# Forward pass mixing windowed attention, gated recurrences and convolutional feed-forward layers

A Trainium2 kernel in raw Bass, and a series of changes to it. Each change is traced through the code, then its result is given.

Five engine programs run side by side and are ordered by named semaphores from `S`. `pe` transposes the token tiles into the four `pm` banks of PSUM, the vector and scalar engines copy them into `h`, and `norm_high` and `norm_low` split the scaled `h` into `act_hi` and `act_lo`. Each `gemm` runs eight steps per iteration: weights arrive in four `raw` slots, are split into `w_hi` and `w_lo`, and feed three matmuls per tile, with `landed`, `hi_done`, `split_done`, `used` and `bank_free` passing the slots and banks along. Generators such as `norm_side` and `even` are advanced once per step, so that norm and mixer work is interleaved with the projections. In the first iteration, `norm_side(0)` finishes the token transposes, sums squares for `rstd`, and loads and prepares the gate and convolution parameters.

## The inputs

The reference program's inputs, by name, type and shape:

~~~text
x: float32 [1, 256, 2048]
meta_tokens: float32 [16, 2048]
norm_mix: float32 [2, 2048]
norm_ffn: float32 [2, 2048]
ab_w_in: float32 [1, 2048, 6160]
ab_gate_bias: float32 [1, 16]
ab_q_gain: float32 [1, 128]
ab_k_gain: float32 [1, 128]
ab_rel_bias: float32 [1, 8, 15, 31]
ab_ml_gain: float32 [1, 1024]
ab_w_out: float32 [1, 2048, 2048]
c_w_in: float32 [1, 2048, 6176]
c_gate_up: float32 [1, 2, 16, 1024]
c_gate_bias: float32 [1, 2, 1024]
c_head_gain: float32 [1, 2048]
c_w_out: float32 [1, 2048, 2048]
ffn_w_up: float32 [2, 2048, 11264]
ffn_conv_w: float32 [2, 3, 11264]
ffn_conv_b: float32 [2, 11264]
ffn_w_down: float32 [2, 5632, 2048]
~~~

## The kernel

This version passes the check below. Parts that the changes do not touch are left out, as marked.

~~~python
import numpy as np
import concourse.bass as bass
from concourse import mybir
from contextlib import ExitStack
F32 = mybir.dt.float32
F32R = mybir.dt.float32r
BF16 = mybir.dt.bfloat16
U16 = mybir.dt.uint16
ALU = mybir.AluOpType
ACT = mybir.ActivationFunctionType
AX = mybir.AxisListType
P = 128
D = 2048
KT = D // P
SEQ, META = 256, 16
T = SEQ + META
Q0 = META - 2
TILES = [(0, META), (META, P), (META + P, P)]
EPS = 1e-6
GRID_W, WIN_W, WIN_H, ROWS = 64, 16, 8, SEQ // 64
NA_HEADS, ML_HEADS, GLA_HEADS = 8, 4, 4
NA_UNITS = 2 * NA_HEADS
NA_SCALE = 128 ** -0.5
ML_SCALE = 128 ** -0.5
GLA_SCALE = 256 ** -0.5
GLA_TAU = 16.0
D_FF = 5632
FT = D_FF // P
PARTS = [16, 14, 14]
RANK = 16
NEG = -1.0e30
AB_COLS, C_COLS = 48 * P, 48 * P
GATES, LRS = 16, 2 * RANK
V_MIX, V_FFN, V_ML, V_GLA, V_QG, V_KG, V_GB = 0, 32, 64, 72, 88, 89, 90
V_N = 106
LEVELS = [("in", H) for H in (1, 2, 4, 8, 16, 32, 64)] + [("edge", META), ("edge", META + P)]
NL = len(LEVELS)
class Chain:
    def __init__(self, eng, sem):
        self.eng, self.sem, self.n, self.off = eng, sem, 0, 0
    def link(self, ins):
        ins.then_inc(self.sem, 1)
        self.n += 1
        self.eng.wait_ge(self.sem, self.off + self.n)
# ... lines 45 to 48 left out
    def wait(self, n):
        self.eng.wait_ge(self.sem, self.off + n)
    def enter(self, rounds_before, per):
        self.off = rounds_before * per if per else 0
    def leave(self, rounds, per):
        self.off = 0
        self.n += (rounds - 1) * per
def build(nc, x, meta_tokens, norm_mix, norm_ffn, ab_w_in, ab_gate_bias, ab_q_gain, ab_k_gain,
# ... lines 57 to 59 left out
    state = {"it": 0, "gr": 0}
    def add(name, w, ks, iters, evac, row0=0, col0=0, x0=0, t0=0, **kw):
        ng = 8 // len(ks)
        gemms.append(dict(name=name, w=w, row0=row0, ks=ks, ng=ng, gs=len(ks), iters=iters, col0=col0, evac=evac,
                          x0=x0, t0=t0, it0=state["it"], gr0=state["gr"], **kw))
        state["it"] += iters
        state["gr"] += iters * ng
# ... lines 67 to 71 left out
    def ffn(layer, ready, up_t0, down_t0):
        f0 = 0
        for part, nt in enumerate(PARTS):
            add(f"up{layer}{part}", ffn_w_up[layer], full, nt // 2, "conv", col0=f0 * P, t0=up_t0,
                layer=layer, f0=f0, ready=ready)
            add(f"down{layer}{part}", ffn_w_down[layer], full if nt == 16 else [4, 4, 3, 3], 4, "resid",
                row0=f0, t0=down_t0, mid=True)
            f0 += nt
    ffn(0, 32, 0, 0)
    add("q_in", c_w_in[0], full, 2, "store", p0=0, ready=48, t0=Q0)
    add("k_in", c_w_in[0], full, 2, "store", col0=8 * P, p0=8, ready=48)
    add("v_in", c_w_in[0], full, 4, "v", col0=16 * P, ready=48)
    add("r_in", c_w_in[0], full, 4, "store", col0=32 * P, p0=32, ready=48, t0=Q0)
# ... lines 85 to 87 left out
    G = {g["name"]: g for g in gemms}
# ... lines 89 to 99 left out
    with ctx:
        place = {"at": 16512}
        def sb(name, shape, dt=F32, at=None):
            size = int(np.prod(shape[1:])) * (2 if dt in (BF16, U16) else 4)
            if at is None:
                at = place["at"]
                place["at"] = (at + size + 31) // 32 * 32
            assert at + size <= 229344, (name, at, size)
            return nc.alloc_sbuf_tensor_at(name, shape, dt, offset=at)
        h = sb("h", [P, KT, T])
        act_hi = sb("act_hi", [P, KT, T], F32R)
        act_lo = sb("act_lo", [P, KT, T], F32R)
        raw = sb("raw", [P, 4, 4 * 256])
        w_hi = sb("w_hi", [P, 4, 4 * 256], F32R)
        w_lo = sb("w_lo", [P, 4, 4 * 256], F32R)
        ident = sb("ident", [P, P])
        ones = sb("ones", [P, P])
        vec = sb("vec", [P, V_N])
        conv = sb("conv", [P, 2, 4, 2 * FT])
        tail_w = sb("tail_w", [P, KT, GATES + LRS])
        tail = sb("tail", [LRS, T])
        gate_b = sb("gate_b", [GATES, 1])
        eps = sb("eps", [P, 2])
        ntmp = sb("ntmp", [P, 4, T])
        rstd = sb("rstd", [P, T])
        zone = place["at"]
        TB = T * 4
        proj = sb("proj", [P, 48, T], at=zone)
        v_tok = sb("v_tok", [P, 3, D], at=zone + 48 * TB)
        M = zone + 48 * TB + 3 * D * 4
        row_c = sb("row_c", [ML_HEADS, 2, T], at=M)
        row_f = sb("row_f", [ML_HEADS, 2, T], at=M + 2 * TB)
# ... lines 132 to 141 left out
        SW = META + 2 * P + P + META
# ... lines 143 to 161 left out
        ge = sb("ge", [P, 2, T], at=zone + 40 * TB)
        gl_e = sb("gl_e", [P, 2, 2, 2, T], at=M)
        at_t = sb("at_t", [P, 2, 2, T], at=M + 8 * TB)
        at_m = sb("at_m", [META, 2, T], at=M + 12 * TB)
        lmask = sb("lmask", [P, 7, P], BF16, at=M + 14 * TB)
        MT = max(PARTS)
        g_hi = sb("g_hi", [P, MT, T], F32R, at=zone)
        g_lo = sb("g_lo", [P, MT, T], F32R, at=zone + MT * TB)
        acc = sb("acc", [P, 2, 2, T], at=zone + 2 * MT * TB)
        sg = sb("sg", [P, 2, T], at=zone + (2 * MT + 4) * TB)
        gp = sb("gp", [P, 2, T], at=zone + (2 * MT + 6) * TB)
        un = sb("un", [P, 2, 2, T], at=zone + (2 * MT + 8) * TB)
        sq = sb("sq", [P, KT, T], at=zone + 48 * TB)
        tok = sb("tok", [P, 3, D], at=zone)
        stage = sb("stage", [P, 9, P], at=M)
        ostage = sb("ostage", [P, 2, D], at=zone + 48 * TB)
        ps = ctx.enter_context(nc.psum_tensor("ps", [P, 8, 512], F32))
        pm = [ps[:, 4 + b, :] for b in range(4)]
        names = {}
        def S(name):
            if name not in names:
                names[name] = ctx.enter_context(nc.semaphore(name))
            return names[name]
        landed = [S(f"weights_landed{j}") for j in range(4)]
        all_sems = """const_done param_in conv_in tail_in c_tail_in meta_in gup_in hi_done split_done used bank_free u_ready conv_mid gates_done
            silu_done mid_done mid_split act_chain dve_chain pool_chain xT_done h_dve h_act par_done par_evac
            sq_ready sq_added ss_ready rt_ready rs_ready x_hi act_ready n_ready tail_scaled tail_done tail_evac
            vt_done vt_copied qk_sq qk_ss qk_rt qk_ready bias_ready
            na_scores na_biased na_max na_exp na_norm na_ptdone na_ptcopied na_pv na_stored mask_done
            nm_scores nm_max nm_exp nm_norm nm_ptdone nm_ptcopied
            ml_sel ml_c ml_cbk ml_ln ml_nm ml_en ml_cols ml_colc ml_cb ml_scores ml_x_done ml_w_done ml_pn ml_used
            ml_ptdone ml_ptcopied ml_pv ml_stored ml_made po_sq po_ss po_rt po_gate
# ... lines 194 to 197 left out
        def bcast(ap, n, at=1):
            dims = [list(v) for v in ap.ap]
            dims.insert(at, [0, n])
            return bass.AP(ap.tensor, ap.offset, dims)
        def strided(ap, dims):
            return bass.AP(ap.tensor, ap.offset, [list(ap.ap[0])] + dims)
        units = [(hd, l) for hd in range(GLA_HEADS) for l in [None] + list(range(NL))]
        UH = 1 + NL
# ... lines 206 to 232 left out
        def o_tile(n):
            hd, e = n // 4, n % 4
            return proj[:, (2 * hd + e) if e < 2 else (8 + 2 * hd + e - 2), :]
        E_ML, E_NA = list(range(32, 40)), list(range(16, 24))
        GL_TICKS = 80
        UNITS_AT = [([u - 1] if units[u - 1][1] is None else []) + [u] for u in level_units]
        GL_VT = {4 * (k + 1): (2 * k, 2 * k + 1) for k in range(8)}
        WEIGH = {9: 0, 10: 1, 11: 2, 13: 3, 18: 4, 19: 5, 21: 6, 22: 7, 27: 8, 29: 9, 30: 10, 31: 11,
                 36: 12, 37: 13, 38: 14, 39: 15}
        SQUARE = {14: 0, 23: 1, 34: 2, 41: 3}
        SILU = {42: 0, 48: 1, 56: 2, 64: 3}
        MAKE = {t0 + k: n0 + k for t0, n0 in ((44, 0), (50, 4), (57, 8), (65, 12)) for k in range(4)}
        HIGH = {61: range(0, 4), 62: range(4, 8), 66: (8, 9), 67: (10, 11), 69: (12, 13), 70: (14, 15)}
        def before(t, table):
            return sum((len(v) if isinstance(v, tuple) else 1) for q, v in table.items() if q < t)
        NORM_V = [V_MIX, V_FFN, V_MIX + KT, V_FFN + KT]
        NORM_READY = [0, 32, 48, 80]
        NORM_EARLY = [0, 8, 12, 8]
        NORM_BEFORE = [None, "na_out", "down02", "gl_out1"]
        VT_COL = [1024 + P * n for n in range(8)] + [P * n for n in range(8)] + [P * n for n in range(16)]
        EVEN_TICKS = 72
        EVEN_VT = {2: ((0, 2), (1, 3)), 3: ((2, 2), (3, 3)), 4: ((4, 2),), 5: ((5, 3),), 6: ((6, 2),), 7: ((7, 3),),
# ... lines 255 to 260 left out
        Y_SPLIT = {53: range(0, 4), 54: range(4, 8)}
# ... lines 262 to 267 left out
        def advance(side):
            next(side, None)
        def finish(side):
            for _ in side:
                pass
# ... lines 273 to 308 left out
        def _(pool):
# ... lines 310 to 350 left out
            for l in range(7):
                H = LEVELS[l][1]
# ... lines 353 to 380 left out
        def _(act):
            chain = Chain(act, S("act_chain"))
            A = nc.scalar.activation
# ... lines 384 to 397 left out
            def load_more(q):
                if q == 0:
                    act.dma_start(gate_b[:, :], ab_gate_bias.rearrange("a g -> g a")).then_inc(S("tail_in"), 16)
                    load_tail(ab_w_in[0], AB_COLS, GATES, 0, "tail_in")
                elif q < 4:
                    for m in range(3 * q - 3, min(3 * q, 8)):
                        load_conv(m)
                else:
                    load_tail(c_w_in[0], C_COLS, LRS, GATES, "c_tail_in")
            def hi(g, it, s):
                n = it + g["it0"]
                kc = g["ks"][s % g["gs"]]
                act.wait_ge(landed[s % 4], n * 32 + 16 * (s // 4 + 1))
                act.wait_ge(S("used"), n * 8 + (s - 3))
                A(w_hi[:, s % 4, 0:kc * 256], raw[:, s % 4, 0:kc * 256], ACT.Copy).then_inc(S("hi_done"), 1)
            def evac(g, i, grp):
                if g["evac"] != "conv":
                    return
                c = i + g["c0"]
                o0 = META if g["t0"] else 0
                if grp == 0 and not (isinstance(c, int) and c == 0):
                    act.wait_ge(S("mid_done"), c * 2)
                act.wait_ge(S("u_ready"), c * 2 + (grp + 1))
                for m in range(2):
                    mt = i * 2 + (grp * FT + g["f0"] + m)
                    ins = A(acc[:, grp, m, o0:T], un[:, grp, m, o0:T], ACT.Identity,
                            bias=conv[:, g["layer"], 3, bass.ds(mt, 1)], scale=conv[:, g["layer"], 1, bass.ds(mt, 1)])
                ins.then_inc(S("conv_mid"), 1)
                if grp == 1:
                    act.wait_ge(S("gates_done"), c + 1)
                    A(sg[:, :, o0:T], acc[:, 0, :, o0:T], ACT.Silu).then_inc(S("silu_done"), 1)
            def gemm(g, first=None, beside=None, last_beside=None):
                def body(i, nxt, ni, side=None, late=False):
                    for s in range(8):
                        if side:
                            advance(side)
                        if s + 3 < 8:
                            hi(g, i, s + 3)
                        elif nxt:
                            hi(nxt, ni, s + 3 - 8)
                        if late:
                            if s >= 6:
                                evac(g, i, s - 6)
                        elif s % g["gs"] == g["gs"] - 1:
                            evac(g, i, s // g["gs"])
                last, start = g["iters"] - 1, 0
                if first:
                    body(0, g, 1, first, late=True)
                    finish(first)
                    start = 1
                if beside:
                    for i in range(start, last):
                        body(i, g, i + 1, beside)
                else:
                    with act.Fori(start, last) as i:
                        body(i, g, i + 1)
                body(last, g["next"], 0, beside or last_beside)
            def norm_high(n, k):
                v0 = NORM_V[n]
                if n:
                    act.wait_ge(S("bank_free"), 2 + G[NORM_BEFORE[n]]["gr0"] + k // 2 + 1)
                A(act_hi[:, k, :], h[:, k, :], ACT.Copy, scale=vec[:, v0 + k:v0 + k + 1]).then_inc(S("x_hi"), 1)
            def norm_early(n):
                for k in range(0, NORM_EARLY[n], 2):
                    norm_high(n, k)
                    norm_high(n, k + 1)
                    yield
            def norm(n):
                g = G[NORM_BEFORE[n]]
                act.wait_ge(S("used"), 8 * (g["it0"] + g["iters"]))
                for k in range(NORM_EARLY[n], KT):
                    norm_high(n, k)
            def norm_side(n):
                for q in range(4):
                    if n == 0:
                        act.wait_ge(S("h_dve"), q + 1)
                        act.wait_ge(S("h_act"), q + 1)
                    A(sq[:, 4 * q:4 * q + 4, :], h[:, 4 * q:4 * q + 4, :], ACT.Square).then_inc(S("sq_ready"), 1)
                    if n == 0:
                        load_more(q)
                    yield
                if n == 0:
                    load_more(4)
                yield
                act.wait_ge(S("ss_ready"), n + 1)
                A(rstd[:, :], pm[0][:, 0:T], ACT.Sqrt, bias=eps[:, 0:1], scale=1.0 / D).then_inc(S("rt_ready"), 1)
                yield
                if n == 0:
                    yield
                    act.wait_ge(S("par_done"), 2)
                    flat = conv[:, :, :, :].rearrange("p a b c -> p (a b c)")
                    A(flat[:, 0:440], pm[2][:, 0:440], ACT.Copy)
                    A(flat[:, 440:704], pm[3][:, 0:264], ACT.Copy).then_inc(S("par_evac"), 1)
                    yield
            def vt_copy(n, b):
                act.wait_ge(S("vt_done"), n + 1)
                c = VT_COL[n]
                A(v_tok[0:META, 0, c:c + P], pm[b][0:META, 2 * P:3 * P], ACT.Copy)
                A(v_tok[:, 1:3, c:c + P], strided(pm[b], [[P, 2], [1, P]]), ACT.Copy).then_inc(S("vt_copied"), 1)
            def load_bias(n):
                hd, qt = n // 2, n % 2
# ... lines 499 to 506 left out
            def even():
                M_ = ML_HEADS
                for t in range(EVEN_TICKS):
# ... lines 510 to 522 left out
                    if t == 5:
                        act.wait_ge(S("ml_cols"), 1)
                        A(cols[:, 1:3, :, :, :].rearrange("p a b c d -> p (a b c d)"), pm[0][:, 16:48], ACT.Copy)
                        A(cols[0:META, 0, :, :, :].rearrange("p b c d -> p (b c d)"), pm[0][0:META, 0:16],
                          ACT.Copy).then_inc(S("ml_colc"), 1)
                    hd = at_tick(t, CB0 + 1, 1, M_)
                    if hd is not None:
# ... lines 530 to 582 left out
                    if t == META0 + 2:
                        act.wait_ge(S("nm_ptdone"), 1)
                        A(na_mt[:, :, :], pm[3][0:META, P:2 * P], ACT.Copy).then_inc(S("nm_ptcopied"), 1)
                        act.wait_ge(S("nm_ptcopied"), 1)
                    n = at_tick(t, NA0 + 3, 1, NA_UNITS)
                    if n is not None:
# ... lines 589 to 596 left out
                        A(pt[:, hd % 2, :, t0:t0 + P], strided(pm[2][:, P - 1:P], [[P, 2], [-1, P]]),
                          ACT.Copy).then_inc(S("na_ptcopied"), 1)
                    hd = at_tick(t, NA0 + 5, 2, NA_HEADS)
                    if hd is not None:
                        act.wait_ge(S("na_pv"), hd + 1)
                        if hd >= 4:
                            act.wait_ge(S("act_ready"), 24 + hd - 3)
                        A(ntmp[:, hd % 4, :], pm[3][:, 0:T], ACT.Copy).then_inc(S("na_stored"), 1)
                        act.wait_ge(S("na_stored"), hd + 1)
                        A(act_hi[:, 8 + hd, :], ntmp[:, hd % 4, :], ACT.Copy).then_inc(S("x_hi"), 1)
                    n = at_tick(t, NA0 + 1, 1, NA_UNITS)
                    if n is not None:
# ... lines 609 to 615 left out
                    for k in Y_SPLIT.get(t, ()):
                        act.wait_ge(S("used"), 8 * (G["ml_out"]["it0"] - 1) + 5 + k // 4)
                        act.wait_ge(S("ml_made"), k + 1)
                        A(act_hi[:, k, :], y_ml[:, k, :], ACT.Copy).then_inc(S("x_hi"), 1)
                    yield
            act.wait_ge(S("const_done"), 3)
            A(rstd[:, 0:1], ones[:, 0:1], ACT.Copy)
            act.wait_ge(S("par_done"), 1)
            A(vec[:, :], ps[:, 2, 0:V_N], ACT.Copy).then_inc(S("par_evac"), 1)
            act.wait_ge(S("par_evac"), 1)
            for k in range(KT):
                if k % 4 == 0:
                    act.wait_ge(S("h_dve"), k // 4 + 1)
                if k % 4 == 2:
                    act.wait_ge(S("xT_done"), k + 2)
                    A(h[:, k:k + 2, :], ps[:, 6:8, 0:T], ACT.Copy).then_inc(S("h_act"), 1)
                    act.wait_ge(S("h_act"), k // 4 + 1)
                norm_high(0, k)
                if k % 4 == 3 and k < 12:
                    s = k // 4
                    act.wait_ge(landed[s], 16)
                    A(w_hi[:, s, :], raw[:, s, :], ACT.Copy).then_inc(S("hi_done"), 1)
            mixers = even()
            gemm(G["ml_in"], first=norm_side(0), last_beside=mixers)
            gemm(G["na_in"], beside=mixers)
            gemm(G["ml_out"], beside=mixers)
            finish(mixers)
            gemm(G["na_out"], last_beside=norm_early(1))
# ... lines 644 to 653 left out
            def gates_side():
                yield from norm_side(2)
                yield
                act.wait_ge(S("gup_in"), 1)
                for j in range(2):
                    act.dma_start(gup[RANK * j:RANK * (j + 1), j, :], c_gate_up[0, j]).then_inc(S("gup_in"), 16)
                yield
            def decays():
# ... lines 662 to 677 left out
            def gla():
                for t in range(GL_TICKS):
                    for n in GL_VT.get(t - 1, ()):
                        vt_copy(16 + n, 2 + n % 2)
                    if t - 1 in WEIGH:
                        n = WEIGH[t - 1]
                        act.wait_ge(S("gl_pv"), n + 1)
                        A(o_tile(n)[:, Q0:T], pm[2 + n % 2][:, Q0:T], ACT.Copy).then_inc(S("gl_stored"), 1)
                    if t in SILU:
                        hd = SILU[t]
# ... lines 688 to 702 left out
                    for v in ((0, 1) if t == 0 else (t + 1,)):
                        if v < len(level_units):
# ... lines 705 to 707 left out
                            e = gl_e[:, v % 2, :, :, t0:t1]
                            A(e, e, ACT.Exp, scale=1.0 / GLA_TAU).then_inc(S("gl_exp"), 1)
                    for k in HIGH.get(t, ()):
                        high(k)
                    yield
            def high(k):
                act.wait_ge(S("n_ready"), k + 1)
                act.wait_ge(S("used"), 8 * (G["gl_out0"]["it0"] - 1) + 5 + k // 4)
                A(act_hi[:, k, Q0:T], o_tile(k)[:, Q0:T], ACT.Copy).then_inc(S("x_hi"), 1)
            decay = decays()
            gemm(G["q_in"], first=gates_side(), beside=decay)
# ... lines 719 to 727 left out
            def ending():
                for t in range(8 * 4 + 6):
                    for b in range(2):
                        q = at_tick(t, 8 + 2 + 2 * b, 8, 4)
                        if q is not None:
                            n = 2 * q + b
                            act.wait_ge(S("out_done"), n + 1)
                            A(ostage[:, b, 512 * q:512 * (q + 1)], pm[n % 4][:, :], ACT.Copy).then_inc(S("out_evac"), 1)
                    yield
            end = ending()
# ... lines 738 to 740 left out
        def _(dve):
            chain = Chain(dve, S("dve_chain"))
            V = nc.vector
            link = chain.link
            V.memset(ones[:, :], 1.0).then_inc(S("const_done"), 1)
            V.memset(eps[:, 0:1], EPS)
            V.memset(eps[:, 1:2], EPS / GLA_SCALE ** 2).then_inc(S("const_done"), 1)
            dve.sem_inc(S("bank_free"), 2)
            def lo(g, it, s):
                kc = g["ks"][s % g["gs"]]
                dve.wait_ge(S("hi_done"), (it + g["it0"]) * 8 + (s + 1))
                V.tensor_tensor(w_lo[:, s % 4, 0:kc * 256], raw[:, s % 4, 0:kc * 256],
                                w_hi[:, s % 4, 0:kc * 256].bitcast(F32), ALU.subtract).then_inc(S("split_done"), 1)
            def evac(g, i, grp):
                n = i + g["it0"]
                pair = grp % 2
                t0 = g["t0"]
                banks = ps[:, 2 * pair:2 * pair + 2, 0:T - t0]
                dve.wait_ge(S("used"), n * 8 + g["gs"] * (grp + 1))
                if g["evac"] == "resid":
                    hh = h[:, bass.ds(i * (2 * g["ng"]) + 2 * grp, 2), t0:T]
                    V.tensor_tensor(hh, banks, hh, ALU.add).then_inc(S("bank_free"), 1)
                    return
                rs = bcast(rstd[:, t0:T], 2)
                if g["evac"] == "v":
                    gi = g["ng"] * i + grp
                    if gi >= 2:
                        dve.wait_ge(S("vt_done"), 16 + 2 * gi - 2)
                    V.tensor_tensor(ntmp[:, 2 * (gi % 2):2 * (gi % 2) + 2, :], banks, rs, ALU.mult).then_inc(S("bank_free"), 1)
                    return
                if g["evac"] == "store":
                    o = proj[:, bass.ds(i * 4 + (g["p0"] + 2 * grp), 2), t0:T]
                    V.tensor_tensor(o, banks, rs, ALU.mult).then_inc(S("bank_free"), 1)
                    return
                c = i + g["c0"]
                o0 = META if t0 else 0
                b1 = max(o0, 1)
                V.tensor_tensor(un[:, grp, :, t0:T], banks, rs, ALU.mult).then_inc(S("u_ready"), 1)
                dve.wait_ge(S("u_ready"), c * 2 + (grp + 1))
                dve.sem_inc(S("bank_free"), 1)
                dve.wait_ge(S("conv_mid"), c * 2 + (grp + 1))
                wt = [conv[:, g["layer"], tap, :] for tap in range(4)]
                mt = [i * 2 + (grp * FT + g["f0"] + m) for m in range(2)]
                before = []
                for m in range(2):
                    before.append(chain.mark(V.scalar_tensor_tensor(
                        acc[:, grp, m, b1:T], un[:, grp, m, b1 - 1:T - 1], wt[0][:, bass.ds(mt[m], 1)],
                        acc[:, grp, m, b1:T], ALU.mult, ALU.add)))
                for m in range(2):
                    chain.wait(before[m])
                    ins = V.scalar_tensor_tensor(acc[:, grp, m, o0:T - 1], un[:, grp, m, o0 + 1:T],
                                                 wt[2][:, bass.ds(mt[m], 1)], acc[:, grp, m, o0:T - 1], ALU.mult, ALU.add)
                if grp == 0:
                    ins.then_inc(S("gates_done"), 1)
                    dve.wait_ge(S("gates_done"), c + 1)
                    return
                link(ins)
                dve.wait_ge(S("silu_done"), c + 1)
                for m in range(2):
                    V.tensor_tensor(gp[:, m, o0:T], sg[:, m, o0:T], acc[:, 1, m, o0:T], ALU.mult).then_inc(S("mid_done"), 1)
                high = []
                for m in range(2):
                    dve.wait_ge(S("mid_done"), c * 2 + (m + 1))
                    high.append(chain.mark(V.tensor_copy(g_hi[:, bass.ds(i * 2 + m, 1), o0:T], gp[:, m:m + 1, o0:T])))
                for m in range(2):
                    k = bass.ds(i * 2 + m, 1)
                    chain.wait(high[m])
                    ins = V.tensor_tensor(g_lo[:, k, o0:T], gp[:, m:m + 1, o0:T], g_hi[:, k, o0:T].bitcast(F32), ALU.subtract)
                ins.then_inc(S("mid_split"), 1)
                dve.wait_ge(S("mid_split"), c + 1)
            def gemm(g, first=None, beside=None, last_beside=None):
                per = 7 if g["evac"] == "conv" else 0
                def body(i, nxt, ni, side=None, late=False):
                    for s in range(8):
                        if side:
                            advance(side)
                        if s + 3 < 8:
                            lo(g, i, s + 3)
                        elif nxt:
                            lo(nxt, ni, s + 3 - 8)
                        if late:
                            if s >= 6:
                                evac(g, i, s - 6)
                        elif s % g["gs"] == g["gs"] - 1:
                            evac(g, i, s // g["gs"])
                last, start = g["iters"] - 1, 0
                if first:
                    body(0, g, 1, first, late=True)
                    finish(first)
                    start = 1
                if beside:
                    for i in range(start, last):
                        body(i, g, i + 1, beside)
                else:
                    n0 = chain.n
                    with dve.Fori(start, last) as i:
                        chain.enter(i - start, per)
                        body(i, g, i + 1)
                    assert chain.n - n0 == per, (chain.n - n0, per)
                    chain.leave(last - start, per)
                body(last, g["next"], 0, beside or last_beside)
            def norm_low(n, k):
                v0, base = NORM_V[n], NORM_READY[n]
                dve.wait_ge(S("x_hi"), base + k + 1)
                V.scalar_tensor_tensor(act_lo[:, k, :], h[:, k, :], vec[:, v0 + k:v0 + k + 1], act_hi[:, k, :].bitcast(F32),
                                       ALU.mult, ALU.subtract).then_inc(S("act_ready"), 1)
            def norm_early(n):
                for k in range(0, NORM_EARLY[n], 2):
                    norm_low(n, k)
                    norm_low(n, k + 1)
                    yield
# ... lines 852 to 854 left out
            def norm_side(n):
                for t in range(5):
                    if t == (4 if n == 0 else 1) and n in (0, 2):
                        o, w = (0, GATES) if n == 0 else (GATES, LRS)
                        if n == 0:
                            dve.wait_ge(S("tail_in"), 32)
                        else:
                            dve.wait_ge(S("c_tail_in"), 16)
                        V.tensor_tensor(tail_w[:, :, o:o + w], tail_w[:, :, o:o + w],
                                        bcast(vec[:, NORM_V[n]:NORM_V[n] + KT], w, 2), ALU.mult).then_inc(S("tail_scaled"), 1)
                    yield
                dve.wait_ge(S("rt_ready"), n + 1)
                V.reciprocal(rstd[:, :], rstd[:, :]).then_inc(S("rs_ready"), 1)
                dve.wait_ge(S("rs_ready"), n + 1)
                yield
                if n in (0, 2):
                    w = GATES if n == 0 else LRS
                    dve.wait_ge(S("tail_done"), n // 2 + 1)
                    ins = V.tensor_tensor(tail[0:w, :], pm[1][0:w, 0:T], rstd[0:w, :], ALU.mult)
                    if n == 0:
                        link(ins)
                        ins = V.tensor_scalar(tail[0:w, :], tail[0:w, :], gate_b[:, :], None, ALU.add)
                    ins.then_inc(S("tail_evac"), 1)
                    yield
# ... lines 879 to 952 left out
            def even():
                one = bass.AP(ones, 0, [[P, ML_HEADS], [0, T]])
                for t in range(EVEN_TICKS):
                    if t == 2:
                        dve.wait_ge(S("ml_ln"), 1)
                        link(V.scalar_tensor_tensor(row_l[:, :, :], row_f[:, :, :], 0.0, row_l[:, :, :], ALU.min, ALU.subtract))
                        V.tensor_tensor_scan(turn(row_b, 0), one, turn(row_l, 0), 0.0, ALU.mult, ALU.add)
                        link(V.tensor_tensor_scan(turn(row_b, 1), one, turn(row_l, 1), 0.0, ALU.mult, ALU.add))
                        V.tensor_tensor(row_c[:, :, :], row_c[:, :, :], row_b[:, :, :], ALU.subtract).then_inc(S("ml_c"), 1)
                        dve.wait_ge(S("ml_c"), 1)
                    if t == 3:
                        V.tensor_tensor_scan(turn(row_m, 0), one, turn(row_c, 0), 0.0, ALU.mult, ALU.max)
                        link(V.tensor_tensor_scan(turn(row_m, 1), one, turn(row_c, 1), 0.0, ALU.mult, ALU.max))
                        link(V.scalar_tensor_tensor(row_l[:, :, :], row_b[:, :, :], -1.0, row_m[:, :, :], ALU.mult, ALU.subtract))
                        V.tensor_scalar(row_m[:, :, :], row_m[:, :, :], -1.0, None, ALU.mult).then_inc(S("ml_nm"), 1)
                    if t == MIX0:
                        dve.wait_ge(S("ml_colc"), 1)
                        dve.wait_ge(S("mask_done"), 2)
                    u = at_tick(t, MIX0 + 1, UNIT, 3 * ML_HEADS)
                    if u is not None:
                        mix_p(u)
                    u = at_tick(t, MIX0, UNIT, 3 * ML_HEADS)
                    if u is not None:
                        mix_x(u)
                    hd = at_tick(t, MIX0 + 12, PER_HEAD, ML_HEADS)
                    if hd is not None:
                        dve.wait_ge(S("po_rt"), hd + 1)
                        link(V.reciprocal(e_rr[:, :], e_rr[:, :]))
                        for k in (2 * hd, 2 * hd + 1):
                            link(V.scalar_tensor_tensor(y_ml[:, k, :], y_ml[:, k, :], vec[:, V_ML + k:V_ML + k + 1], e_rr[:, :],
                                                        ALU.mult, ALU.mult))
                            dve.wait_ge(S("po_gate"), hd + 1)
                            V.tensor_tensor(y_ml[:, k, :], y_ml[:, k, :], proj[:, 40 + k, :], ALU.mult).then_inc(S("ml_made"), 1)
                    k = at_tick(t, QK0 + 2, 2, NA_HEADS)
                    if k is not None:
                        normed_q(k)
                    k = at_tick(t, QK0 + 3, 2, NA_HEADS)
                    if k is not None:
                        normed_k(k)
                    if t == META0 + 1:
                        meta_queries()
                    n = at_tick(t, NA0 + 1, 1, NA_UNITS)
                    if n is not None:
                        soft_a(n)
                        soft_b(n)
                    for k in Y_SPLIT.get(t, ()):
                        dve.wait_ge(S("x_hi"), KT + k + 1)
                        V.tensor_tensor(act_lo[:, k, :], y_ml[:, k, :], act_hi[:, k, :].bitcast(F32),
                                        ALU.subtract).then_inc(S("act_ready"), 1)
                    hd = at_tick(t, NA0 + 5, 2, NA_HEADS)
                    if hd is not None:
                        low(hd)
                    yield
# ... lines 1006 to 1089 left out
                link(V.scalar_tensor_tensor(o, o, vec[:, V_GLA + k:V_GLA + k + 1], rr, ALU.mult, ALU.mult))
                V.tensor_tensor(o, o, proj[:, 32 + k, Q0:T], ALU.mult).then_inc(S("n_ready"), 1)
            def low_gla(k):
                dve.wait_ge(S("x_hi"), 64 + k + 1)
                V.tensor_tensor(act_lo[:, k, Q0:T], o_tile(k)[:, Q0:T], act_hi[:, k, Q0:T].bitcast(F32),
                                ALU.subtract).then_inc(S("act_ready"), 1)
            def fill_h(k):
                dve.wait_ge(S("xT_done"), k + 2)
                V.tensor_copy(h[:, k:k + 2, :], ps[:, 4:6, 0:T]).then_inc(S("h_dve"), 1)
            fill_h(0)
            for k in range(KT):
                if k % 4 == 0:
                    if k >= 8:
                        fill_h(k)
                    dve.wait_ge(S("h_dve"), k // 4 + 1)
                if k == 0:
                    dve.wait_ge(S("par_evac"), 1)
                if k % 4 == 2:
                    dve.wait_ge(S("h_act"), k // 4 + 1)
                norm_low(0, k)
                if k == 3:
                    fill_h(4)
                if k % 4 == 3 and k < 12:
                    lo(gemms[0], 0, k // 4)
            mixers = even()
            gemm(G["ml_in"], first=norm_side(0), last_beside=mixers)
            gemm(G["na_in"], beside=mixers)
            gemm(G["ml_out"], beside=mixers)
# ... lines 1118 to 1139 left out
            ffn_stage(1, 3)
            gemm(G["down12"])
        @block.tensor
        def _(pe):
            mm = nc.tensor.matmul
            tr = nc.tensor.transpose
            def gemm(g, first=None, beside=None, last_beside=None):
                mid = g.get("mid")
                xh, xl = (g_hi, g_lo) if mid else (act_hi, act_lo)
                t0 = g["t0"]
                def body(i, side=None):
                    n = i + g["it0"]
                    for s in range(8):
                        grp, c = s // g["gs"], s % g["gs"]
                        kc, k0 = g["ks"][c], sum(g["ks"][:c])
                        if c == 0:
                            pe.wait_ge(S("bank_free"), i * g["ng"] + (g["gr0"] + grp + 1))
                        if grp == 0:
                            if mid:
                                pe.wait_ge(S("mid_split"), g["c0"] + (k0 + kc + 1) // 2)
                            else:
                                pe.wait_ge(S("act_ready"), g["ready"] + k0 + kc)
                        pe.wait_ge(S("split_done"), n * 8 + (s + 1))
                        for m in range(2):
                            o = ps[:, 2 * (grp % 2) + m, 0:T - t0]
                            for k in range(kc):
                                kk = g["x0"] + k0 + k
                                w0 = k * 256 + m * P
                                wh, wl = w_hi[:, s % 4, w0:w0 + P], w_lo[:, s % 4, w0:w0 + P]
                                end = c == g["gs"] - 1 and k == kc - 1
                                mm(o, wh, xh[:, kk, t0:T], start=(c == 0 and k == 0), stop=False)
                                mm(o, wh, xl[:, kk, t0:T], start=False, stop=False)
                                ins = mm(o, wl, xh[:, kk, t0:T], start=False, stop=end)
                        ins.then_inc(S("used"), 1)
                        if side:
                            advance(side)
                start = 0
                if first:
                    body(0, first)
                    finish(first)
                    start = 1
                last = g["iters"] - 1
                if beside:
                    for i in range(start, last):
                        body(i, beside)
                else:
                    with pe.Fori(start, last) as i:
                        body(i)
                body(last, beside or last_beside)
            def turn_in(k):
                pe.wait_ge(S(f"tok_in{k // 4}"), 16)
                if k == 0:
                    pe.wait_ge(S("meta_in"), 16)
                if k >= 4:
                    pe.wait_ge(S("h_dve" if k % 4 < 2 else "h_act"), k // 4)
                for tt, (t0, tn) in enumerate(TILES):
                    ins = tr(pm[k % 4][:, t0:t0 + tn], tok[0:tn, tt, k * P:(k + 1) * P], ident[0:tn, 0:tn])
                ins.then_inc(S("xT_done"), 1)
            def norm_side(n):
                for t in range(4):
                    if n == 0 and t < 2:
                        for k in range(8 + 4 * t, 12 + 4 * t):
                            turn_in(k)
                    yield
                if n == 0:
                    pe.wait_ge(S("h_dve"), 4)
                    pe.wait_ge(S("h_act"), 4)
                pe.wait_ge(S("sq_added"), 3 * n + 3)
                for k in range(4):
                    ins = mm(pm[0][:, 0:T], ones[:, :], sq[:, k, :], start=(k == 0), stop=(k == 3))
                ins.then_inc(S("ss_ready"), 1)
                yield
                if n in (0, 2):
                    o, w = (0, GATES) if n == 0 else (GATES, LRS)
                    pe.wait_ge(S("tail_scaled"), n // 2 + 1)
                    for k in range(KT):
                        ins = mm(pm[1][0:w, 0:T], tail_w[:, k, o:o + w], h[:, k, :], start=(k == 0), stop=(k == KT - 1))
                    ins.then_inc(S("tail_done"), 1)
                    yield
                if n == 0:
                    pe.wait_ge(S("conv_in"), 16 * 8)
                    for j in range(8):
                        b = pm[2] if j < 5 else pm[3]
                        ins = tr(b[:, 88 * (j % 5):88 * (j % 5 + 1)], stage[0:88, j, :], ident[0:88, 0:88])
                    ins.then_inc(S("par_done"), 1)
                    yield
            def vt(n, src, b):
                tr(pm[b][0:META, 2 * P:3 * P], src[:, 0:META], ident[:, :])
                tr(pm[b][:, 0:P], src[:, META:META + P], ident[:, :])
                tr(pm[b][:, P:2 * P], src[:, META + P:T], ident[:, :]).then_inc(S("vt_done"), 1)
            def weigh(o, v0, ptt, ptm):
                mm(o, v_tok[0:META, 0, v0:v0 + P], ptm, start=True, stop=False)
# ... lines 1232 to 1377 left out
            def gla():
                pe.wait_ge(S("bank_free"), 2 + G["v_in"]["gr0"])
                pe.wait_ge(S("gu_x"), 8)
                for t in range(GL_TICKS):
# ... lines 1382 to 1387 left out
                    for n in GL_VT.get(t, ()):
                        pe.wait_ge(S("bank_free"), 2 + G["v_in"]["gr0"] + n // 2 + 1)
                        vt(16 + n, ntmp[:, n % 4, :], 2 + n % 2)
                    if t in WEIGH:
# ... lines 1392 to 1403 left out
            def unit(u):
# ... lines 1405 to 1408 left out
                if l is None:
                    L, R = proj[:, 8 + 2 * hd:10 + 2 * hd, :], proj[:, 2 * hd:2 * hd + 2, :]
                    kind, H = "in", 1
                else:
# ... lines 1413 to 1415 left out
                    L, R = gl_e[:, v % 2, 1], gl_e[:, v % 2, 0]
# ... lines 1417 to 1428 left out
                    ins = gram(b[:, 2 * P:3 * P + META], META + P, P, 0, META + P, L, R)
                ins.then_inc(S("gl_g"), 1)
            pe.wait_ge(S("const_done"), 3)
            for k in range(8):
                if k == 2:
                    pe.wait_ge(S("param_in"), 16 * 7)
                    tr(ps[:, 2, 0:V_N], stage[0:V_N, 8, :], ident[0:V_N, 0:V_N]).then_inc(S("par_done"), 1)
                turn_in(k)
            mixers = even()
            gemm(G["ml_in"], first=norm_side(0), last_beside=mixers)
            gemm(G["na_in"], beside=mixers)
            gemm(G["ml_out"], beside=mixers)
            finish(mixers)
# ... lines 1442 to 1461 left out
            def ending():
                for t in range(8 * 4 + 6):
                    for b in range(2):
                        q = at_tick(t, 8 + 1 + 2 * b, 8, 4)
                        if q is not None:
                            n, t0 = 2 * q + b, TILES[1 + b][0]
                            pe.wait_ge(S("bank_free"), 2 + G["down12"]["gr0"] + 2 * (q + 1))
                            if n >= 4:
                                pe.wait_ge(S("out_evac"), n - 3)
# ... lines 1471 to 1477 left out
_INS = ["x", "meta_tokens", "norm_mix", "norm_ffn", "ab_w_in", "ab_gate_bias", "ab_q_gain", "ab_k_gain",
        "ab_rel_bias", "ab_ml_gain", "ab_w_out", "c_w_in", "c_gate_up", "c_gate_bias", "c_head_gain",
        "c_w_out", "ffn_w_up", "ffn_conv_w", "ffn_conv_b", "ffn_w_down"]
def kernel(**inputs):
# ... lines 1482 to 1487 left out
    for name in _INS:
        v = _np.ascontiguousarray(inputs[name])
        arrays[f"in_{name}"] = v
        args.append(nc.dram_tensor(f"in_{name}", v.shape, _mybir.dt.from_np(v.dtype), kind="ExternalInput").ap())
    args.append(nc.dram_tensor("out_y", (1, SEQ, D), _mybir.dt.float32, kind="ExternalOutput").ap())
# ... lines 1493 to 1496 left out
~~~

## The check

Each version is built for the chip and then run in the instruction-level simulator with its race detector on. The run must end, and the outputs must be finite and agree with the reference within bounds. A version can fail by a data race (a PSUM bank conflict among them), a semaphore race, a deadlock, NaN or inf, wrong values, a read of memory that it has not written, or a refusal by the build. The simulator fills memory that was never written with NaN and refuses most reads of bytes that still belong to an earlier tile.

## Change 1, to the kernel above

~~~diff
--- before.py
+++ after.py
@@ -1093,22 +1093,16 @@
                 dve.wait_ge(S("x_hi"), 64 + k + 1)
                 V.tensor_tensor(act_lo[:, k, Q0:T], o_tile(k)[:, Q0:T], act_hi[:, k, Q0:T].bitcast(F32),
                                 ALU.subtract).then_inc(S("act_ready"), 1)
-            def fill_h(k):
-                dve.wait_ge(S("xT_done"), k + 2)
-                V.tensor_copy(h[:, k:k + 2, :], ps[:, 4:6, 0:T]).then_inc(S("h_dve"), 1)
-            fill_h(0)
             for k in range(KT):
                 if k % 4 == 0:
-                    if k >= 8:
-                        fill_h(k)
+                    dve.wait_ge(S("xT_done"), k + 2)
+                    V.tensor_copy(h[:, k:k + 2, :], ps[:, 4:6, 0:T]).then_inc(S("h_dve"), 1)
                     dve.wait_ge(S("h_dve"), k // 4 + 1)
                 if k == 0:
                     dve.wait_ge(S("par_evac"), 1)
                 if k % 4 == 2:
                     dve.wait_ge(S("h_act"), k // 4 + 1)
                 norm_low(0, k)
-                if k == 3:
-                    fill_h(4)
                 if k % 4 == 3 and k < 12:
                     lo(gemms[0], 0, k // 4)
             mixers = even()
@@ -1202,6 +1196,7 @@
                             turn_in(k)
                     yield
                 if n == 0:
+                    pe.wait_ge(S("x_hi"), KT)
                     pe.wait_ge(S("h_dve"), 4)
                     pe.wait_ge(S("h_act"), 4)
                 pe.wait_ge(S("sq_added"), 3 * n + 3)
~~~

The change removes `fill_h`, makes each `h_dve` copy at the top of its own group of four in the vector engine's startup loop, and adds a wait on `x_hi` for `KT` in `pe`'s `norm_side`. Two things are to be checked: whether `x_hi` can reach `KT` without work that `pe` issues after that wait, and whether each later `h_dve` copy depends on nothing that itself waits for it.

`x_hi` rises once per `norm_high(0, k)` in the scalar engine's startup loop, so `KT` = 16 needs k = 15. That loop waits for `h_dve` up to 4, `xT_done` up to 16 and `landed[0]` to `landed[2]`. In `pe`, `norm_side` yields four times before the new wait: `turn_in(8)` to `turn_in(11)` run at t = 0 and `turn_in(12)` to `turn_in(15)` at t = 1. All 16 transposes are in front of the wait. `pe` has also passed `split_done` 3 there, which needs `hi_done` 3 and with it those three `landed` waits. Nothing issued after the wait feeds `x_hi`.

The copies at k = 4, 8 and 12 wait for `xT_done` 6, 10 and 14. The transposes `turn_in(5)`, `turn_in(9)` and `turn_in(13)` wait for `h_dve` 1, 2 and 3, each the copy before. The vector engine reaches the copies through `lo`, which wants `hi_done` 1, 2 and 3; the scalar engine posts these at k = 3, 7 and 11, ahead of its own waits for `h_dve` 2, 3 and 4. No copy waits on its own consumer.

Verdict: it passes the check.

Result: the version passed the check.

## Change 2, on top of change 1

~~~diff
--- before.py
+++ after.py
@@ -35,6 +35,7 @@
 V_N = 106
 LEVELS = [("in", H) for H in (1, 2, 4, 8, 16, 32, 64)] + [("edge", META), ("edge", META + P)]
 NL = len(LEVELS)
+PAR0 = 288
 class Chain:
     def __init__(self, eng, sem):
         self.eng, self.sem, self.n, self.off = eng, sem, 0, 0
@@ -454,8 +455,7 @@
                 body(last, g["next"], 0, beside or last_beside)
             def norm_high(n, k):
                 v0 = NORM_V[n]
-                if n:
-                    act.wait_ge(S("bank_free"), 2 + G[NORM_BEFORE[n]]["gr0"] + k // 2 + 1)
+                act.wait_ge(S("bank_free"), 2 + G[NORM_BEFORE[n]]["gr0"] + k // 2 + 1)
                 A(act_hi[:, k, :], h[:, k, :], ACT.Copy, scale=vec[:, v0 + k:v0 + k + 1]).then_inc(S("x_hi"), 1)
             def norm_early(n):
                 for k in range(0, NORM_EARLY[n], 2):
@@ -621,20 +621,17 @@
             act.wait_ge(S("const_done"), 3)
             A(rstd[:, 0:1], ones[:, 0:1], ACT.Copy)
             act.wait_ge(S("par_done"), 1)
-            A(vec[:, :], ps[:, 2, 0:V_N], ACT.Copy).then_inc(S("par_evac"), 1)
+            A(vec[:, :], pm[0][:, PAR0:PAR0 + V_N], ACT.Copy).then_inc(S("par_evac"), 1)
             act.wait_ge(S("par_evac"), 1)
             for k in range(KT):
-                if k % 4 == 0:
-                    act.wait_ge(S("h_dve"), k // 4 + 1)
-                if k % 4 == 2:
-                    act.wait_ge(S("xT_done"), k + 2)
-                    A(h[:, k:k + 2, :], ps[:, 6:8, 0:T], ACT.Copy).then_inc(S("h_act"), 1)
-                    act.wait_ge(S("h_act"), k // 4 + 1)
-                norm_high(0, k)
-                if k % 4 == 3 and k < 12:
-                    s = k // 4
-                    act.wait_ge(landed[s], 16)
-                    A(w_hi[:, s, :], raw[:, s, :], ACT.Copy).then_inc(S("hi_done"), 1)
+                act.wait_ge(S("xT_done"), k + 1)
+                A(act_hi[:, k, :], pm[k % 4][:, 0:T], ACT.Copy, scale=vec[:, V_MIX + k:V_MIX + k + 1]).then_inc(S("x_hi"), 1)
+                if k % 4 == 3:
+                    A(h[:, k - 1:k + 1, :], ps[:, 6:8, 0:T], ACT.Copy).then_inc(S("h_act"), 1)
+                    if k < 12:
+                        s = k // 4
+                        act.wait_ge(landed[s], 16)
+                        A(w_hi[:, s, :], raw[:, s, :], ACT.Copy).then_inc(S("hi_done"), 1)
             mixers = even()
             gemm(G["ml_in"], first=norm_side(0), last_beside=mixers)
             gemm(G["na_in"], beside=mixers)
@@ -1185,6 +1182,7 @@
                 if k == 0:
                     pe.wait_ge(S("meta_in"), 16)
                 if k >= 4:
+                    pe.wait_ge(S("x_hi"), k - 3)
                     pe.wait_ge(S("h_dve" if k % 4 < 2 else "h_act"), k // 4)
                 for tt, (t0, tn) in enumerate(TILES):
                     ins = tr(pm[k % 4][:, t0:t0 + tn], tok[0:tn, tt, k * P:(k + 1) * P], ident[0:tn, 0:tn])
@@ -1427,7 +1425,7 @@
             for k in range(8):
                 if k == 2:
                     pe.wait_ge(S("param_in"), 16 * 7)
-                    tr(ps[:, 2, 0:V_N], stage[0:V_N, 8, :], ident[0:V_N, 0:V_N]).then_inc(S("par_done"), 1)
+                    tr(pm[0][:, PAR0:PAR0 + V_N], stage[0:V_N, 8, :], ident[0:V_N, 0:V_N]).then_inc(S("par_done"), 1)
                 turn_in(k)
             mixers = even()
             gemm(G["ml_in"], first=norm_side(0), last_beside=mixers)
~~~

The change computes the first `act_hi` straight from `pm[k % 4]`, copies `h` afterwards, moves the parameter transpose to `pm[0]` at `PAR0`, and adds an `x_hi` wait to `turn_in`. Two things are to be checked: whether every reader of `pm[k % 4]` finishes before that bank's columns are rewritten, and whether the transpose at `PAR0` leaves `turn_in(0)`'s columns and their readers undisturbed.

From k = 4 on, `turn_in(k)` waits for `x_hi` at `k - 3`, the `act_hi` copy of tile k - 4, which held the bank before. It also waits for `h_dve` or `h_act` at `k // 4`, the `h` copy of that same group. Both of these readers are thus done before `turn_in` rewrites the bank.

`pm[0]` is bank 4. `turn_in(0)` fills columns 0 to 271 and the parameter transpose columns 288 to 393, so their bytes are disjoint. At `k == 2`, `pe` has issued `turn_in(0)` and `turn_in(1)`; `xT_done` reaches 2 and the vector engine's `V.tensor_copy(h[:, k:k + 2, :], ps[:, 4:6, 0:T])` reads banks 4 and 5. Between `turn_in(1)` and the transpose `pe` waits only for `param_in`; its first `h_dve` wait is in `turn_in(4)`. Write and read of bank 4 are unordered. The Trainium skill's PSUM page counts this as a collision whatever the columns, and the read can return wrong data.

The scalar engine's reads of `pm[0]` and `pm[1]` are also unordered against that copy, but they follow `par_done`, which this transpose posts.

Verdict: it fails with a data race.

Result: the version failed with a data race.

~~~text
PsumBankConflict: PSUM bank conflict (core 0): PE WRITE(ps) and the earlier DVE READ(ps) both use PSUM bank 4, partitions 0-31, and nothing orders them: the earlier instruction is DVE instruction #4 and engine PE is only synchronized with DVE instructions through #3. Two engines may not access one 2048-byte PSUM bank within the same 32-partition quadrant at the same time, reads included and whether or not their bytes overlap (here partitions 0-127 on DVE and 0-127 on PE): the bank is one single-ported RAM per partition and the hardware does not arbitrate. On trn2 the NEFF runs to completion and NRT reports TRAINIUM_NC_ERROR_TYPE_PSUM_COLLISION (NRT_EXEC_COMPLETED_WITH_ERR, code 1004), a colliding read can return corrupted data and a colliding Activation or DVE write is mostly dropped; measured for every pairing of a PE write, an Activation read or write and a DVE read or write in one block, clean across quadrants and across banks. Order the two with a semaphore wait, or put them on different banks. (neuron-cc's scheduler fences such pairs, in a pass concourse does not run; Tile serializes the accesses to each PSUM bank.)
[cut]
~~~

## Change 3, on top of change 1

~~~diff
--- before.py
+++ after.py
@@ -1196,7 +1196,6 @@
                             turn_in(k)
                     yield
                 if n == 0:
-                    pe.wait_ge(S("x_hi"), KT)
                     pe.wait_ge(S("h_dve"), 4)
                     pe.wait_ge(S("h_act"), 4)
                 pe.wait_ge(S("sq_added"), 3 * n + 3)
~~~

The change removes `pe`'s wait on `x_hi` for `KT` before the sum-of-squares matmuls in `norm_side`. Two things are to be checked: whether the `h_dve` and `h_act` waits cover every reader of the `pm` banks that `norm_side` then overwrites, and whether each later `pe` read of `act_hi` and `act_lo` is ordered by `act_ready` without the removed wait.

After the removed line, `norm_side(0)` writes `pm[0]` with the sum of squares, `pm[1]` with the gate product, and `pm[2]` and `pm[3]` with transposes of `stage`. Their startup readers are the vector copies of `ps[:, 4:6, 0:T]` at k = 0, 4, 8, 12 and the scalar copies of `ps[:, 6:8, 0:T]` at k = 2, 6, 10, 14. These post `h_dve` and `h_act`, four each, and `pe` still waits for 4 on both. `norm_high`, the poster of `x_hi` here, itself reads `h` and no bank. The same two waits cover all 16 tiles of `h` that the gate product reads.

The removed wait ran at the fifth advance of the side, after step s = 4. The vector engine's `evac` calls at s = 6 and 7 of this iteration, for two groups, give four steps per group, so group 0 had already read its activation tiles by then. What orders those reads is `pe.wait_ge(S("act_ready"), g["ready"] + k0 + kc)` before each step of group 0. `norm_low` posts `act_ready` only after waiting for `x_hi` at `k + 1`. Group 1 reads the same tiles later in `pe`'s program, behind those waits.

Verdict: it passes the check.

Result: the version passed the check.

## Change 4, on top of change 3

~~~diff
--- before.py
+++ after.py
@@ -1185,6 +1185,7 @@
                 if k == 0:
                     pe.wait_ge(S("meta_in"), 16)
                 if k >= 4:
+                    pe.wait_ge(S("x_hi"), k - 3)
                     pe.wait_ge(S("h_dve" if k % 4 < 2 else "h_act"), k // 4)
                 for tt, (t0, tn) in enumerate(TILES):
                     ins = tr(pm[k % 4][:, t0:t0 + tn], tok[0:tn, tt, k * P:(k + 1) * P], ident[0:tn, 0:tn])
~~~

The change adds a wait on `x_hi` for `k - 3` to `turn_in` for every `k` from 4 up. Two things are to be checked: whether the scalar engine can bring `x_hi` to `k - 3` using only transposes that `pe` has already issued, and whether the waits inside `norm_side` close no cycle with `hi_done`, `split_done` and `act_ready` in the first `gemm` iteration.

`x_hi` at `k - 3` is posted by `norm_high(0, k - 4)`. For tile j = k - 4 the scalar loop has waited for `h_dve` up to j // 4 + 1 and, from j % 4 = 2, for `xT_done` 4 * (j // 4 + 1). That count equals 4 * (k // 4), never above k, and `turn_in(0)` to `turn_in(k - 1)` are already issued. The vector copy behind `h_dve` needs two transposes fewer. `par_done` 1, needed for `vec`, is posted at k = 2. The transposes are there for every k from 4 to 15.

For k = 4 to 7 the scalar engine posts `x_hi` 1 to 4 before its first `landed` wait. `turn_in(8)` to `turn_in(11)` need `x_hi` 5 to 8, behind `hi_done` 1; `pe` has already passed `split_done` 1 at s = 0, which implies it. `turn_in(12)` to `turn_in(15)` need 9 to 12, behind `hi_done` 2; `split_done` 2 at s = 1 implies that. `act_ready` for later tiles and `split_done` 3 are asked at s = 2 and after, when all 16 transposes are issued. No circle closes.

Verdict: it passes the check.

Result: the version passed the check.
